# A change to a kernel

A Trainium2 kernel in raw Bass. Each change is traced through the code before it is run; then its result is given, and at the end why.

## The inputs

From the reference program:

~~~python
D_MODEL = 1024
BATCH = 1
SEQ = 512
DEPTH = 2
CTX_LEN = 256
GRID_W = 64
N_MIXERS = 2
N_CONV_LAYERS = (DEPTH + 1) // 2
N_RET_LAYERS = DEPTH // 2
CONV_WIDTH = 31
RET_HEADS = 4
RET_DK = D_MODEL // RET_HEADS
RET_DV = D_MODEL // RET_HEADS
RET_QK = RET_HEADS * RET_DK
RET_V = RET_HEADS * RET_DV
RET_IN = 2 * RET_QK + 3 * RET_V
RET_CHUNK = 128
FFN_DIM = ((8 * D_MODEL // 3 + 127) // 128) * 128
FFN_CONV_WIDTH = 3
ROPE_BASE = 10000.0
NORM_EPS = 1e-6
GN_EPS = 1e-5
kernel_name = "hybrid_conformer_retention_dit"
_drawn_inputs = setup_inputs
def setup_inputs(seed: int = 0) -> dict:
    key = jax.random.key(seed)
    ks = jax.random.split(key, 32)
    f32 = jnp.float32
    d, f = D_MODEL, FFN_DIM
    na, nb = N_CONV_LAYERS, N_RET_LAYERS
    def nrm(k, shape, scale):
        return jax.random.normal(k, shape, f32) * scale
    base_decay = jnp.asarray(np.log(-np.log(1.0 - 2.0 ** (-5.0 - np.arange(RET_HEADS)))), dtype=f32)
    return {
        "x": nrm(ks[0], (BATCH, SEQ, d), 1.0),
        "c": nrm(ks[1], (BATCH, d), 1.0),
        "ctx": nrm(ks[2], (BATCH, CTX_LEN, d), 1.0),
        "c_ctx": nrm(ks[3], (d,), 1.0),
        "ada_w": nrm(ks[4], (DEPTH, d, 6 * d), 0.5 * d ** -0.5),
        "ada_b": nrm(ks[5], (DEPTH, 6 * d), 0.01),
        "norm1_g": 1.0 + nrm(ks[6], (DEPTH, d), 0.02),
        "norm2_g": 1.0 + nrm(ks[7], (DEPTH, d), 0.02),
        "conv_pw1_w": nrm(ks[8], (na, d, 2 * d), d ** -0.5),
        "conv_pw1_b": nrm(ks[9], (na, 2 * d), 0.01),
        "conv_dw_w": nrm(ks[10], (na, CONV_WIDTH, d), CONV_WIDTH ** -0.5),
        "conv_dw_b": nrm(ks[11], (na, d), 0.01),
        "conv_ln_g": 1.0 + nrm(ks[12], (na, d), 0.02),
        "conv_ln_b": nrm(ks[13], (na, d), 0.01),
        "conv_pw2_w": nrm(ks[14], (na, d, d), d ** -0.5),
        "conv_pw2_b": nrm(ks[15], (na, d), 0.01),
        "ret_w_in": nrm(ks[16], (nb, d, RET_IN), d ** -0.5),
        "ret_w_out": nrm(ks[17], (nb, RET_V, d), RET_V ** -0.5),
        "ret_decay_f": base_decay[None, :] + nrm(ks[18], (nb, RET_HEADS), 0.01),
        "ret_decay_b": base_decay[None, :] + nrm(ks[19], (nb, RET_HEADS), 0.01),
        "ret_gn_f": 1.0 + nrm(ks[20], (nb, RET_V), 0.02),
        "ret_gn_b": 1.0 + nrm(ks[21], (nb, RET_V), 0.02),
        "ffn_w_in": nrm(ks[22], (DEPTH, d, 2 * f), d ** -0.5),
        "ffn_dw_w": nrm(ks[23], (DEPTH, FFN_CONV_WIDTH, f), FFN_CONV_WIDTH ** -0.5),
        "ffn_dw_b": nrm(ks[24], (DEPTH, f), 0.01),
        "ffn_w_out": nrm(ks[25], (DEPTH, f, d), f ** -0.5),
        "final_g": 1.0 + nrm(ks[26], (d,), 0.02),
    }
def setup_inputs(seed=0):
    import zlib
    import numpy as np
    out = dict(_drawn_inputs(seed))
    spreads = {}
    factors = {'ada_b': 2.978,
     'norm1_g': 5.068,
     'norm2_g': 6.264,
     'conv_pw1_b': 8.0,
     'conv_dw_b': 8.0,
     'conv_ln_g': 8.0,
     'conv_ln_b': 8.0,
     'conv_pw2_b': 8.0,
     'ret_gn_f': 8.0,
     'ret_gn_b': 8.0,
     'ffn_dw_b': 8.0,
     'final_g': 2.792}
    for name, (base, spread) in spreads.items():
        noise = np.random.default_rng([zlib.crc32(name.encode()), seed]).standard_normal(out[name].shape)
        drawn = base * np.exp(spread * noise) if base else spread * noise
        out[name] = __import__('jax').numpy.asarray(drawn.astype(out[name].dtype))
    for name, factor in factors.items():
        out[name] = (out[name] * factor).astype(out[name].dtype)
    return out
~~~

## The kernel

This version passes the check below. Parts that the changes do not touch are left out, as marked.

~~~python
from contextlib import ExitStack
import concourse.bass as bass
from concourse import mybir
F32 = mybir.dt.float32
F32R = mybir.dt.float32r
ALU = mybir.AluOpType
ACT = mybir.ActivationFunctionType
ds = bass.ds
P = 128
D = 1024
KT = D // P
LAT, CTX = 512, 256
TOK = LAT + CTX
LT, CT = LAT // P, CTX // P
PART = CTX
DEPTH = 2
F = ((8 * D // 3 + 127) // 128) * 128
# ... lines 18 to 27 stand in the diff
NORM_EPS, GN_EPS = 1e-6, 1e-5
CHUNKS = [FT - 16, 8, 8]
RING = 4
PW1, PW2 = 0, KT
FFN0 = PW2 + KT // 2
FFN_BLOCKS = FT + 4 * len(CHUNKS)
RET = FFN0 + FFN_BLOCKS
RET_OUT = RET + 5 * HEADS
# ... lines 36 to 38 left out
NORM_PARTS = [3, 3, 3, 3, 2, 2]
PARTS_BEFORE = [sum(NORM_PARTS[:n]) for n in range(7)]
FULL = KT // 2
# ... lines 42 to 44 left out
S_XT = 0
S_PW1 = S_XT + 12
S_LN = S_PW1 + 2 * KT
# ... lines 48 to 52 left out
S_RET_OUT = S_RET + HEAD_USES * HEADS
# ... lines 54 to 63 left out
def sq_count(norm, u, t=None):
    if u < FULL and t is None:
        return SQ_BEFORE[norm] + u + 1
    at = 0 if norm == 2 and u < FULL else (3 * FULL if norm == 2 else FULL)
    return SQ_BEFORE[norm] + at + FULL * t + u % FULL + 1
def add_count(norm, u, t=None):
    if u < FULL and t is None:
        return ADDS_BEFORE[norm] + u
    if u < FULL:
        return ADDS_BEFORE[norm] + (FULL - 1) * t + u
    return ADDS_BEFORE[norm] + (3 if norm == 2 else 1) * (FULL - 1) + FULL * t + u % FULL + 1
ADA_B = 0
NORM1, NORM2 = 96, 112
PW1_B, DW_B, LN_G, LN_B, PW2_B, FFN_DW_B, FINAL_G, C_COL = 128, 144, 152, 160, 168, 176, 220, 228
# ... lines 78 to 85 stand in the diff
             ffn_w_out, final_g, eye, ages, tri_low, tri_up, rope_row, rope_col, token_cols, out):
    with ExitStack() as stack:
        def sb(name, shape, dt=F32, where=stack):
            return where.enter_context(nc.sbuf_tensor(name, shape, dt))
        def sem(name):
            return stack.enter_context(nc.semaphore(name))
        X = sb("X", [P, KT, TOK])
# ... lines 93 to 97 left out
        rstd = sb("rstd", [P, TOK])
        sq = sb("sq", [P, 2, TOK])
        tmp = sb("tmp", [P, 2, TOK])
        par = sb("par", [P, 768])
# ... lines 102 to 107 left out
        pw2_gb = sb("pw2_gb", [P, KT, 2])
        decay_log = sb("decay_log", [P, 2 * HEADS])
        lgam = sb("lgam", [P, 2 * HEADS])
        ngam = sb("ngam", [P, 2 * HEADS])
        lgam512 = sb("lgam512", [P, 2 * HEADS])
        rrow = sb("rrow", [P, 2, ROWS])
        rcol = sb("rcol", [P, 2, GRID_W])
# ... lines 115 to 127 stand in the diff
            m32 = sb("m32", [P, 2, TOK], F32, ph)
        with ExitStack() as ph:
            y_hi = sb("y_hi", [P, KT, LAT], F32R, ph)
            y_lo = sb("y_lo", [P, KT, LAT], F32R, ph)
            qT = sb("qT", [P, 2, LAT], F32, ph)
            kT = sb("kT", [P, 2, LAT], F32, ph)
            V = sb("V", [P, LT, DH], F32, ph)
            scores = sb("scores", [P, 2, 10 * P], F32, ph)
            state = sb("state", [P, 2, 2, DH], F32, ph)
            decay = sb("decay", [P, 2, LAT], F32, ph)
            iota = sb("iota", [P, LAT], F32, ph)
            tlow = sb("tlow", [P, P], F32, ph)
            tup = sb("tup", [P, P], F32, ph)
            gn_st = sb("gn_st", [P, LT, 6], F32, ph)
            gn_mv = sb("gn_mv", [P, LT, 2], F32, ph)
# ... lines 143 to 148 stand in the diff
        ada_first = [ada[:], w_raw[:].rearrange("p (h k) n -> p h (k n)", h=2).rearrange("p h (k n) -> p h k n", n=GROUP * P),
                     ada_more[:], ada[:]]
        norm_buf = [tmp[:, 0], tmp[:, 1], sq[:, 0], sq[:, 1]]
        q_dec = tmp[:, 0:2, :].rearrange("p a b -> p (a b)")[:, 0:2 * LAT].rearrange("p (a b) -> p a b", a=2)
        rot = tmp[:, 0:2, :].rearrange("p a b -> p (a b)")[:, 2 * LAT:3 * LAT]
        cosd = rstd[:, 0:LAT]
        gate = sq[:, 0:2, :].rearrange("p a b -> p (a b)")[:, 0:LT * DH].rearrange("p (a b) -> p a b", a=LT)
        gn_row = sq[:, 0:2, :].rearrange("p a b -> p (a b)")[:, LT * DH:LT * DH + 2 * DH].rearrange(
            "p (a b) -> p a b", a=2)
        kctx = q_dec.rearrange("p a b -> p (a b)").rearrange("p (d t v) -> p d t v", d=2, t=CT)
        vctx = rot.rearrange("p (t v) -> p t v", t=CT)
        xin = conv[:, :, :].rearrange("p a b -> p (a b)")[:, 0:6 * D].rearrange("p (t d) -> p t d", t=6)
# ... lines 161 to 167 stand in the diff
        unit_done = sem("unit_done")
        slot_read = [sem("slot_read0"), sem("slot_read1")]
        par_rows = sem("par_rows")
        consts_in = sem("consts_in")
        eye_in = sem("eye_in")
        ages_in = sem("ages_in")
        tokens_in = [sem("tokens_in0"), sem("tokens_in1"), sem("tokens_in2")]
# ... lines 175 to 185 left out
        ada_T = sem("ada_T")
        mod_sum = sem("mod_sum")
        mod_ready = sem("mod_ready")
        xT_done = sem("xT_done")
        sq_ready = sem("sq_ready")
        ssq_ready = sem("ssq_ready")
        sq_summed = sem("sq_summed")
# ... lines 193 to 198 stand in the diff
        rstd_ready = sem("rstd_ready")
        scaled = sem("scaled")
        h_hi_ready = sem("h_hi_ready")
        h_lo_ready = sem("h_lo_ready")
        sig_ready = sem("sig_ready")
        tap_done = sem("tap_done")
        mu_summed = sem("mu_summed")
# ... lines 206 to 216 left out
        gn_in = sem("gn_in")
# ... lines 218 to 229 left out
        y_step = sem("y_step")
# ... lines 231 to 235 left out
        LATS, CTXS = slice(0, LAT), slice(LAT, TOK)
        FIRST_CTX = [ps[:, 2, 0:CTX], ps[:, 6, 0:CTX]]
        def part(t):
            return slice(t * PART, (t + 1) * PART)
        def groups(both):
            return [(0, LATS), (1, CTXS)] if both else [(0, LATS)]
        def stat_bank(norm, t):
            bank = (1, 4, 5)[t] if norm < 2 else 6 + (PARTS_BEFORE[norm] + t) % 2
            return ps[:, bank, 0:PART]
# ... lines 245 to 249 left out
        def conv_part(j, t):
            return conv[:, j, t * PART:(t + 1) * PART] if t < 2 else conv[:, j, CTX_OUT:OUTW]
# ... lines 252 to 257 left out
        def _(sp):
            for n, (lo, rows, src) in enumerate([
# ... lines 260 to 263 left out
                    (DW_B, 8, dw_b.rearrange("l (t p) -> (l t) p", p=P)),
# ... lines 265 to 276 left out
                sp.dma_start(prow[r0:r0 + rows, lo // P, :], src).then_inc(par_rows, 16)
                if n == 0:
                    sp.dma_start(ident[:], eye).then_inc(eye_in, 16)
            for dst, src in ((rrow[:], rope_row), (rcol[:], rope_col), (tcol[:], token_cols),
                             (decay_log[:, 0:HEADS], decay_f.to_broadcast([P, HEADS])),
                             (decay_log[:, HEADS:], decay_b.to_broadcast([P, HEADS]))):
                sp.dma_start(dst, src).then_inc(consts_in, 16)
# ... lines 284 to 297 left out
            def load_cols(first, w, n):
                with sp.Fori(0, n // 2) as i:
                    for u in range(4):
                        load(2 * first + 4 * i + u, u, w[:, ds(i * (4 * P) + u * P, P)])
            def load_ffn(first, layer):
                w_in, w_out = ffn_w_in[layer], ffn_w_out[layer]
                f = 0
                for n in CHUNKS:
                    load_pairs(first, w_in[:, f * P:], F, n)
                    load_cols(first + n, w_out[f * P:(f + n) * P, :], 4)
                    first += n + 4
                    f += n
            def load_conv(unit):
                if unit < 2 * KT:
                    col = unit // 2 * P + unit % 2 * D
                    load(unit, unit % RING, pw1_w[0][:, col:col + P])
                else:
                    col = (unit - 2 * KT) * P
                    load(unit, unit % RING, pw2_w[0][:, col:col + P])
# ... lines 317 to 334 left out
            for h in range(HEADS):
                for part in range(5):
                    for u in range(2):
                        unit = 2 * (RET + 5 * h + part) + u
                        load(unit, unit % RING, ret_w_in[0][:, part * D + h * DH + u * P:part * D + h * DH + (u + 1) * P])
            load_cols(RET_OUT, ret_w_out[0], KT // 2)
            load_ffn(FFN1, 1)
            for t in range(2):
                for jj in range(KT // 2):
                    n = 4 * t + jj
                    sp.wait_ge(slot_read[n % 2], (S_OUT + n) // 2 + 1)
# ... lines 346 to 350 left out
        def _(pool):
# ... lines 352 to 355 left out
            for m in range(4):
                for half in range(2):
                    if m == 3:
                        pool.wait_ge(ada_done, half + 1)
                    if m == 0 and half:
                        pool.wait_ge(par_rows, 16 * 16)
                    rows = slice(half * D // 2, (half + 1) * D // 2)
# ... lines 363 to 388 stand in the diff
                return nc.tensor.matmul(o, a, b, start=first, stop=last, skip_group_check=True)
            def slot_free(s, half):
                p = s % 2
                if half is None:
                    half = s // 2
                if not (isinstance(half, int) and half < 1):
                    pe.wait_ge(slot_read[p], half)
            def unit_product(unit, r, kt, src, streams, ready=None, done=unit_done, k0=0, k1=None):
                s_hi, s_lo = src
                pe.wait_ge(lo_ready, unit + 1)
                for n, (o, toks) in enumerate(streams):
# ... lines 400 to 408 left out
            def slot(p, bank):
                return ps[:, 3 * p + bank, :]
            def pair_block(blk, q, s, half, src, both, ready):
                slot_free(s, half)
                for h in range(2):
                    streams = [(slot(s % 2, h), LATS)]
                    if both:
                        streams.append((slot(s % 2, 2)[:, h * CTX:(h + 1) * CTX], CTXS))
                    unit_product(2 * blk + h, 2 * q + h, KT, src, streams, ready)
            def sum_squares(norm, t):
                g = PARTS_BEFORE[norm] + t
                pe.wait_ge(ssq_ready, add_count(norm, KT - 1, t))
                pe.wait_ge(std_ready, g - 1)
                mm(stat_bank(norm, t), mean_of[:], rstd[:, part(t)], True, True).then_inc(sq_summed, 1)
            def sum_tiles(norm, t, n_at, steps, src):
                for n in range(steps):
                    pe.wait_ge(stat_sq, n_at + n + 1)
                    tiles = src(n)
                    for a, tile in enumerate(tiles):
# ... lines 428 to 430 left out
            def first_two(blk, s, kt, src, both, ready):
                streams = [[(ps[:, u, :], LATS)] + ([(FIRST_CTX[u], CTXS)] if both else []) for u in range(2)]
# ... lines 433 to 437 left out
            def out_phase(blk, s, kt, src, both, ready):
                first_two(blk, s, kt, src, both, ready)
                for i in range(2):
                    for u in range(4):
                        if i == 0 and u < 2:
                            continue
                        slot_free(s + u, s // 2 + 2 * i + u // 2)
                        streams = [(slot((s + u) % 2, 0), LATS)] + \
                            ([(slot((s + u) % 2, 2)[:, 0:CTX], CTXS)] if both else [])
                        unit_product(2 * blk + 4 * i + u, u, kt, src, streams, ready)
            def part_slot_free(s, n):
                if n < 2:
                    slot_free(s + n, None)
                elif n >= 6:
                    pe.wait_ge(slot_read[(s + n) % 2], (s + n) // 2 - 2)
# ... lines 453 to 461 left out
            def retention_out(blk, s, norm):
# ... lines 463 to 465 left out
                pe.wait_ge(y_lo_ready, 2 * (HEADS - 1))
# ... lines 467 to 470 left out
                pe.wait_ge(y_lo_ready, 2 * HEADS)
# ... lines 472 to 484 left out
            def ada_products(m):
                if not isinstance(m, int) or m:
                    pe.wait_ge(ada_row_ready, m)
                first = isinstance(m, int) and m < 4
# ... lines 489 to 536 left out
            def pw1_body(i):
                for q in range(2):
                    b = 2 * i + q
                    pe.wait_ge(slot_read[0], b + S_PW1 // 2)
# ... lines 541 to 562 left out
            for j in range(KT):
# ... lines 564 to 568 left out
                pe.wait_ge(conv_ready, j + 1)
# ... lines 570 to 633 left out
            def transposes(h):
                pe.wait_ge(y_step, 3 * (h + 1))
# ... lines 636 to 639 left out
            def context_state(h, s):
                slot_free(s + 3, None)
                pe.wait_ge(slot_read[0], (s + 2) // 2 + 1)
# ... lines 643 to 649 left out
            for h in range(HEADS):
# ... lines 651 to 669 left out
                if h == 0:
                    pe.wait_ge(h_lo_ready, h_at + 3 * KT)
# ... lines 672 to 687 left out
                for d in range(2):
# ... lines 689 to 694 left out
                    for i in range(LT):
                        o = ps[:, 3 + i // 2, (i % 2) * DH:(i % 2 + 1) * DH]
                        js = range(0, i + 1) if d == 0 else range(i, LT)
                        for n, j in enumerate(js):
                            at = sum((LT - a) if d == 0 else (a + 1) for a in range(j)) + (i - j if d == 0 else i)
# ... lines 700 to 718 left out
        def _(act):
            A = nc.scalar.activation
            def split_hi(unit, r):
# ... lines 722 to 727 left out
                A(w_hi[:, r, :], w_raw[:, r, :], ACT.Copy).then_inc(hi_ready, 1)
            def split_hi_at(base, i, off):
# ... lines 730 to 734 left out
                A(w_hi[:, unit % RING, :], w_raw[:, unit % RING, :], ACT.Copy).then_inc(hi_ready, 1)
            def bank(p, b):
                return ps[:, 3 * p + b, :]
            def square(norm, u, w, t=None):
# ... lines 739 to 742 left out
                elif u >= 3:
                    act.wait_ge(ssq_ready, add_count(norm, u - 2, t))
                A((rstd if u == 0 else sq[:, u % 2])[:, cols], X[:, u, cols], ACT.Square).then_inc(sq_ready, 1)
            def root(norm, t):
                act.wait_ge(sq_summed, PARTS_BEFORE[norm] + t + 1)
                A(rstd[:, part(t)], stat_bank(norm, t), ACT.Sqrt, bias=eps[:, 0:1]).then_inc(std_ready, 1)
            def norm_hi(norm, t, tiles):
                n_at = KT * (PARTS_BEFORE[norm] + t)
                def hi(j):
                    b = norm_buf[j % 4][:, part(t)]
                    if norm == 1:
                        act.wait_ge(modulated, KT * t + j + 1)
                        A(H_hi[:, j, part(t)], b, ACT.Copy).then_inc(h_hi_ready, 1)
                    else:
                        A(H_hi[:, j, part(t)], b, ACT.Identity, bias=shift(norm, t, j)).then_inc(h_hi_ready, 1)
                for n, j in enumerate(tiles):
                    act.wait_ge(scaled, n_at + j + 1)
                    if norm != 1:
                        hi(j)
                        continue
                    b = norm_buf[j % 4][:, part(t)]
                    A(b, b, ACT.Silu, scale=par[:, LN_G + j:LN_G + j + 1], bias=par[:, LN_B + j:LN_B + j + 1]) \
                        .then_inc(modulated, 1)
                    if n:
                        hi(tiles[n - 1])
                if norm == 1 and tiles:
                    hi(tiles[-1])
            def ada_copy(m):
# ... lines 771 to 773 left out
                A(ada_row(m), ps[:, 6, :], ACT.Copy).then_inc(ada_row_ready, 1)
# ... lines 775 to 780 left out
            for v in range(2):
                A(silu_c[:, :, v], par[:, C_COL + 8 * v:C_COL + 8 * v + 8], ACT.Silu).then_inc(silu_c_ready, 1)
            def token_squares(t):
                for jj in range(KT // 2):
                    s = S_XT + 4 * t + jj
                    act.wait_ge(slot_read[s % 2], s // 2 + 1)
                    if jj >= 2:
                        act.wait_ge(stat_used, 3 * t + jj - 1)
                    A(first_squares(t, jj), X[:, 2 * jj:2 * jj + 2, part(t)], ACT.Square).then_inc(stat_sq, 1)
# ... lines 790 to 796 left out
            ada_copy(1)
            split_hi(0, 0)
            split_hi(1, 1)
            ada_copy(2)
            split_hi(2, 2)
            ada_copy(3)
# ... lines 803 to 821 stand in the diff
                split_hi(2 * b + 4, (2 * b + 4) % RING)
                act.wait_ge(unit_done, 2 * b + 2)
                bias = par[:, PW1_B + KT + b:PW1_B + KT + b + 1]
# ... lines 825 to 831 stand in the diff
            def center_squares(t):
                for j in range(KT):
                    if t == 0 or j < KT - 1:
                        act.wait_ge(centered, (0, 8, 15)[t] + j + 1)
                    else:
                        act.wait_ge(slot_read[t - 1], S_LN // 2 + 1)
                    if j >= 4:
                        act.wait_ge(stat_used, 9 + 7 * t + j - 3)
                    A(norm_buf[j % 4][:, part(t)], conv_part(j, t), ACT.Square).then_inc(stat_sq, 1)
# ... lines 841 to 847 left out
            def gated(p, both, gates, bias=None, lat=None, ctx=None):
                for m, toks in groups(both):
                    if m == 0:
                        src = bank(p, 0) if lat is None else ps[:, lat, :]
                    else:
                        src = bank(p, 2)[:, 0:CTX] if ctx is None else ctx
                    a = A(tmp[:, p, toks], src, ACT.Identity,
                          scale=gates[m], bias=0.0 if bias is None else bias[m])
                a.then_inc(slot_read[p], 1)
            def gated_part(p, b, t, gates, bias=None):
                A(tmp[:, p, part(t)], bank(p, b)[:, 0:PART], ACT.Identity, scale=gates[t // 2],
                  bias=0.0 if bias is None else bias[t // 2]).then_inc(slot_read[p], 1)
# ... lines 860 to 869 left out
            def by_parts(unit, first, s, x_at, e0, parts, layer, gate_at, norm, done_at, beside, bias=False):
                for t in range(parts):
                    for i in range(4):
                        u, n = first + i, 4 * t + i
# ... lines 874 to 882 left out
                        gated_part(p, n // 2 % 3, t, g, [pw2_gb[:, u, m:m + 1] for m in range(2)] if bias else None)
# ... lines 884 to 890 left out
                        if t == parts - 1 and (i < 3 or first == 0):
# ... lines 892 to 927 left out
            def ffn(blk, s, layer, both, x_at):
                f = 0
                for c_no, n in enumerate(CHUNKS):
                    act.wait_ge(x_updated, x_at)
                    def pairs(i):
                        for q in range(2):
# ... lines 934 to 946 left out
                            A(tmp[:, q, 0:w], tmp[:, q, 0:w], ACT.Silu).then_inc(g_silu, 1)
                            act.wait_ge(slot_read[q], i + (s // 2 + 1))
                            A(mid_hi[:, ds(2 * i + q, 1), 0:w], m32[:, q:q + 1, 0:w], ACT.Copy).then_inc(mid_hi_ready, 1)
# ... lines 950 to 962 left out
            A(ngam[:], decay_log[:], ACT.Exp).then_inc(lg_step, 1)
            act.wait_ge(lg_step, 2)
            for h in range(HEADS):
                for d in range(2):
                    A(zeta[:, h, d, :], tcol[:, 2 + 2 * d:4 + 2 * d], ACT.Exp,
                      scale=lgam[:, HEADS * d + h:HEADS * d + h + 1]).then_inc(zeta_ready, 1)
            def y_parts(h):
                act.wait_ge(yT_done, h + 1)
                for f in range(2):
                    A(y_hi[:, 2 * h + f, :], ps[:, 6 + f, :], ACT.Copy).then_inc(y_hi_ready, 1)
            for h in range(HEADS):
# ... lines 974 to 980 left out
                A(decay[:, 1, :], decay[:, 1, :], ACT.Exp, scale=ngam[:, ab[1]]).then_inc(decay_exp, 1)
# ... lines 982 to 989 left out
                A(vctx.rearrange("p a b -> p (a b)"), ps[:, 2, :], ACT.Copy).then_inc(slot_read[0], 1)
# ... lines 991 to 993 left out
                A(state[:].rearrange("p d f v -> p (d f v)"), ps[:, 3:5, :].rearrange("p a b -> p (a b)"),
                  ACT.Copy).then_inc(slot_read[1], 1)
                act.wait_ge(score_read, LT * (h + 1))
                A(decay[:, 0, :], iota[:], ACT.Exp, scale=lgam[:, ab[0]], bias=lgam[:, ab[0]])
                A(decay[:, 1, :], iota[:], ACT.Exp, scale=ngam[:, ab[1]], bias=lgam512[:, ab[1]]).then_inc(decay_exp, 1)
                for d in range(2):
                    act.wait_ge(unit_done, 2 * (blk + 3 + d) + 2)
                    if 2 * h + d >= 1:
                        act.wait_ge(y_step, 3 * h + d)
                    A(gate.rearrange("p a b -> p (a b)"), ps[:, 0:2, :].rearrange("p a b -> p (a b)"), ACT.Silu) \
                        .then_inc(slot_read[0], 1)
# ... lines 1005 to 1011 left out
                    A(gn_mv[:, :, 1], gn_mv[:, :, 1], ACT.Sqrt, bias=eps[:, 1:2]).then_inc(gn_std, 1)
# ... lines 1013 to 1015 left out
            for n in range(8):
# ... lines 1017 to 1021 left out
                A(otok[:, 2 * t:2 * t + 2, 2 * jj * P:2 * (jj + 1) * P],
                  bank(p, 0).rearrange("p (t n) -> p t n", t=2), ACT.Copy).then_inc(slot_read[p], 1)
        @block.vector
        def _(dve):
            v = nc.vector
            def bank(p, b):
                return ps[:, 3 * p + b, :]
# ... lines 1029 to 1034 left out
            def recip(norm, t):
                g = PARTS_BEFORE[norm] + t
                dve.wait_ge(std_ready, g + 1)
                v.reciprocal(rstd[:, part(t)], rstd[:, part(t)]).then_inc(rstd_ready, 1)
                dve.wait_ge(rstd_ready, g + 1)
            def add_squares(norm, u, w, t=None):
# ... lines 1041 to 1045 left out
                v.tensor_tensor(rstd[:, cols], rstd[:, cols], sq[:, u % 2, cols], ALU.add).then_inc(ssq_ready, 1)
            def norm_scale(norm, t, tiles):
                for j in tiles:
                    b = norm_buf[j % 4][:, part(t)]
                    if j >= 4:
                        dve.wait_ge(h_lo_ready, KT * (PARTS_BEFORE[norm] + t) + j - 3)
# ... lines 1052 to 1058 left out
            def norm_lo(norm, t, tiles):
                for j in tiles:
                    dve.wait_ge(h_hi_ready, KT * (PARTS_BEFORE[norm] + t) + j + 1)
                    dst, b, hi = H_lo[:, j, part(t)], norm_buf[j % 4][:, part(t)], H_hi[:, j, part(t)].bitcast(F32)
                    if norm == 1:
                        o = v.tensor_tensor(dst, b, hi, ALU.subtract)
                    else:
                        o = v.scalar_tensor_tensor(dst, b, shift(norm, t, j), hi, ALU.add, ALU.subtract)
                    o.then_inc(h_lo_ready, 1)
# ... lines 1068 to 1073 left out
            def two(ap):
                return ap.unsqueeze(2).to_broadcast([P, ap.shape[1], 2])
            def ada_sum(m, layer, g):
                dve.wait_ge(ada_T, m + 1)
                v.tensor_reduce(mod[:, layer, GROUP * g:GROUP * (g + 1), :],
                                ps[:, 7, :].rearrange("p (t j c) -> p t c j", j=4, c=32)[:, :, 0:2, :],
                                mybir.AxisListType.X, ALU.add).then_inc(mod_sum, 1)
            def modulation(m, layer, t0, t1, at):
                dve.wait_ge(mod_sum, m + 1)
                v.tensor_tensor(mod[:, layer, t0:t1, :], mod[:, layer, t0:t1, :],
                                two(par[:, ADA_B + 48 * layer + t0:ADA_B + 48 * layer + t1]), ALU.add) \
                    .then_inc(mod_ready, 1)
                at += 1
                dve.wait_ge(mod_ready, at)
                for sub, (col, g) in enumerate(((8, NORM1), (32, NORM2))):
                    if t0 <= col < t1:
                        v.scalar_tensor_tensor(gain[:, layer, sub], mod[:, layer, col:col + KT, :], 1.0,
                                               two(par[:, g + KT * layer:g + KT * (layer + 1)]), ALU.add, ALU.mult) \
                            .then_inc(mod_ready, 1)
            for t in range(3):
                if t == 2:
                    dve.wait_ge(par_T, 1)
                    v.tensor_copy(par[:, 0:244], ps[:, 6, 0:244])
                    v.tensor_copy(par[:, 256:504], ps[:, 6, 256:504])
                    for layer in range(DEPTH):
                        o = v.tensor_copy(par[:, FFN_DW_W + P * layer:FFN_DW_W + P * layer + 66],
                                          ps[:, 7, P * layer:P * layer + 66])
                    o.then_inc(par_ready, 1)
                for jj in range(KT // 2):
                    s = S_XT + 4 * t + jj
                    dve.wait_ge(xT_done, s + 1)
                    v.tensor_copy(X[:, 2 * jj:2 * jj + 2, part(t)], bank(s % 2, 0).rearrange("p (a n) -> p a n", a=2)) \
                        .then_inc(slot_read[s % 2], 1)
            for p in range(2):
                dve.wait_ge(slot_read[p], S_PW1 // 2)
# ... lines 1109 to 1115 left out
            split_lo(1, 1)
            ada_sum(2, 0, 2)
            split_lo(2, 2)
            ada_sum(3, 0, 3)
            modulation(3, 0, 0, 16, 0)
            dve.wait_ge(mod_ready, 2)
            for t in range(3):
# ... lines 1123 to 1150 stand in the diff
                dve.wait_ge(sig_ready, b + 1)
# ... lines 1152 to 1167 stand in the diff
            v.tensor_tensor(pw2_gb[:], mod[:, 0, 16:24, :], two(par[:, PW2_B:PW2_B + KT]), ALU.mult) \
                .then_inc(mod_ready, 1)
            def center(t):
                for j in range(KT):
                    last = j == KT - 1
                    mean = bank(0, 0)[:, part(t)] if t < 2 else bank(0, 2)[:, 0:PART]
                    v.tensor_tensor(conv_part(j, t), conv_part(j, t), mean, ALU.subtract) \
                        .then_inc(slot_read[t - 1] if last and t else centered, 1)
# ... lines 1176 to 1180 left out
            dve.wait_ge(slot_read[0], S_LN // 2 + 1)
            dve.wait_ge(slot_read[1], S_LN // 2 + 1)
# ... lines 1183 to 1186 left out
            def residual(s, x_at, i, u, both, col):
                w = TOK if both else LAT
                p = (s + u) % 2
                if isinstance(i, int) and i == 0:
                    dve.wait_ge(slot_read[p], (s + u) // 2 + 1)
                else:
                    dve.wait_ge(slot_read[p], 2 * i + ((s + u) // 2 + 1))
                row = X[:, col, 0:w]
                if not isinstance(col, int):
                    row = row.rearrange("p a b -> p (a b)")
                v.tensor_tensor(row, row, tmp[:, p, 0:w], ALU.add).then_inc(x_updated, 1)
            def residual_part(s, x_at, e, u, t):
                p = (s + e) % 2
                dve.wait_ge(slot_read[p], (s + e) // 2 + 1)
                v.tensor_tensor(X[:, u, part(t)], X[:, u, part(t)], tmp[:, p, part(t)], ALU.add).then_inc(x_updated, 1)
# ... lines 1202 to 1207 left out
            def by_parts(unit, first, s, x_at, e0, parts, norm, before, after):
                for t in range(parts):
                    for i in range(4):
                        u, e = first + i, e0 + 4 * t + i
# ... lines 1212 to 1222 left out
                        if t == parts - 1 and (i < 2 or first == 0):
                            split_lo(unit + 4 + i, i)
                if first:
# ... lines 1226 to 1284 left out
            def ffn(blk, s, layer, both, x_at):
# ... lines 1286 to 1288 left out
                for c_no, n in enumerate(CHUNKS):
                    def pairs(i):
                        for q in range(2):
# ... lines 1292 to 1299 left out
                            for b, t0, m in streams:
                                v.scalar_tensor_tensor(t[:, t0 + 1:t0 + m], b[:, 0:m - 1], wt[0], t[:, t0 + 1:t0 + m],
                                                       ALU.mult, ALU.add).then_inc(g_taps, 1)
                            for n_s, (b, t0, m) in enumerate(streams):
                                dve.wait_ge(g_taps, 2 * steps * i + (t_at + n_s + 1))
                                v.scalar_tensor_tensor(t[:, t0:t0 + m - 1], b[:, 1:m], wt[1], t[:, t0:t0 + m - 1],
                                                       ALU.mult, ALU.add).then_inc(g_taps, 1)
# ... lines 1307 to 1310 left out
                            o.then_inc(slot_read[q], 1)
# ... lines 1312 to 1329 left out
            v.tensor_scalar(lgam[:], ngam[:], -1.0, None, ALU.mult).then_inc(lg_step, 1)
            def grid(ap, parts=slice(0, P)):
                return ap[parts].rearrange("p (r c) -> p r c", c=GRID_W)
            def rotate(p, dst, scale, n, frees=None):
                for f in range(2):
# ... lines 1335 to 1342 left out
                    v.scalar_tensor_tensor(grid(cosd), grid(src), scale, cs[0], ALU.mult, ALU.mult).then_inc(rot_step, 1)
                    for a in range(2):
                        to, frm = slice(64 * a, 64 * a + 64), slice(64 - 64 * a, 128 - 64 * a)
                        o = v.scalar_tensor_tensor(grid(rot, to), grid(src, frm), scale, cs[1][to], ALU.mult, ALU.mult)
                        if f == 1 and a == 1 and frees is not None:
                            o.then_inc(slot_read[p], 1)
                            dve.wait_ge(slot_read[p], frees)
# ... lines 1350 to 1352 left out
                    v.tensor_tensor(dst[:, f, :], cosd, rot, ALU.add).then_inc(rot_step, 1)
            def y_parts(h):
                dve.wait_ge(y_hi_ready, 2 * h + 2)
                for f in range(2):
                    v.tensor_tensor(y_lo[:, 2 * h + f, :], ps[:, 6 + f, :], y_hi[:, 2 * h + f, :].bitcast(F32),
                                    ALU.subtract).then_inc(y_lo_ready, 1)
            for h in range(HEADS):
# ... lines 1360 to 1363 left out
                if h == 0:
                    dve.wait_ge(ages_in, 16 * 3)
                if h:
                    dve.wait_ge(qdec_ready, 2 * h)
                v.tensor_scalar(decay[:, 0, :], iota[:], tcol[:, 0:1], 0.0, ALU.subtract, ALU.max).then_inc(age_ready, 1)
                v.tensor_scalar(decay[:, 1, :], iota[:], tcol[:, 1:2], 0.0, ALU.subtract, ALU.min).then_inc(age_ready, 1)
# ... lines 1370 to 1383 left out
                if h == 0:
                    dve.wait_ge(zeta_ready, 2 * HEADS)
# ... lines 1386 to 1390 left out
                o.then_inc(slot_read[1], 1)
                split_lo(u + 7, (u + 7) % RING)
                split_lo(u + 8, (u + 8) % RING)
                for j in range(LT):
# ... lines 1395 to 1401 left out
                    v.tensor_tensor(scores[:, 1, at1:at1 + (j + 1) * P], b[:, 0:(j + 1) * P],
                                    decay[:, 1, LAT - (j + 1) * P:], ALU.mult).then_inc(score_read, 1)
# ... lines 1404 to 1408 left out
                for d in range(2):
# ... lines 1410 to 1416 left out
                    dve.wait_ge(slot_read[0], (s + 4 + 2 * d) // 2 + 1)
                    dve.wait_ge(gn_in, 32 * (h + 1))
# ... lines 1419 to 1421 left out
                    if n:
                        dve.wait_ge(y_step, 3 * h + d)
# ... lines 1424 to 1434 left out
                    dst = y_tok if d == 0 else q_dec.rearrange("p a b -> p (a b)").rearrange("p (t v) -> p t v", t=LT)
# ... lines 1436 to 1438 left out
                    o.then_inc(slot_read[1], 1)
                    dve.wait_ge(slot_read[1], (s + 5 + 2 * d) // 2 + 1)
                    dve.wait_ge(gate_ready, n + 1)
                    if d == 0:
                        v.tensor_tensor(y_tok, y_tok, gate, ALU.mult).then_inc(y_step, 1)
                    else:
                        v.tensor_tensor(dst, dst, gate, ALU.mult).then_inc(y_step, 1)
                        dve.wait_ge(y_step, 3 * h + 2)
                        v.tensor_tensor(y_tok, y_tok, dst, ALU.add).then_inc(y_step, 1)
# ... lines 1448 to 1457 left out
def shape_constants():
# ... lines 1459 to 1467 left out
    col = np.stack([p, p + LAT - P, CTX - 1 - p, CTX - 1 - P - p, p, p + P], axis=1).astype(f)
# ... lines 1469 to 1491 left out
~~~

## The check

Each version is built for the chip and then run in the instruction-level simulator with its race detector on. The run must end, and the outputs must be finite and agree with the reference within bounds. A version can fail by a data race, a semaphore race, a deadlock, NaN or inf, wrong values, a read of memory that it has not written, or a refusal by the build. The simulator fills memory that was never written with NaN and refuses most reads of bytes that still belong to an earlier tile.

## Change 1, to the kernel above

~~~diff
--- before.py
+++ after.py
@@ -18,10 +18,13 @@
 FT = F // P
 TAPS = 31
 PAD = TAPS // 2
-CTX_PAD = PAD + LAT + PAD
-PADW = CTX_PAD + CTX + PAD
-CTX_OUT = LAT + PAD
+CTX_PAD = PAD + LAT + PAD + 1
+CTX_OUT = CTX_PAD - PAD
 OUTW = CTX_OUT + CTX
+HALF = OUTW // 2
+PHASE = 408
+PADW = 2 * (PHASE + 1)
+QW = HALF + PAD
 HEADS, DH = 4, 256
 GRID_W = 64
 ROWS = LAT // GRID_W
@@ -78,8 +81,11 @@
 DW_W = 256
 FFN_DW_W = 512
 GROUP = 4
-DVE_TAPS = 19
-ACT_TAPS = TAPS - DVE_TAPS
+EVEN_TAPS, ODD_TAPS = (TAPS + 1) // 2, TAPS // 2
+DVE_EVEN = 12
+ACT_EVEN = EVEN_TAPS - DVE_EVEN
+PRODS = ODD_TAPS + ACT_EVEN
+DVE_STEPS = DVE_EVEN + EVEN_TAPS
 PROD_RING = 4
 def backbone(nc, x, c, ctx_tok, c_ctx, ada_w, ada_b, norm1_g, norm2_g, pw1_w, pw1_b, dw_w, dw_b, ln_g, ln_b,
              pw2_w, pw2_b, ret_w_in, ret_w_out, decay_f, decay_b, gn_f, gn_b, ffn_w_in, ffn_dw_w, ffn_dw_b,
@@ -115,13 +121,18 @@
         tcol = sb("tcol", [P, 6])
         zeta = sb("zeta", [P, HEADS, 2, CT])
         with ExitStack() as ph:
-            conv = sb("conv", [P, KT, OUTW + 1], F32, ph)
+            conv = sb("conv", [P, KT, OUTW], F32, ph)
             ada = sb("ada", [P, 2, KT // 2, GROUP * P], F32, ph)
             ada_row0 = sb("ada_row0", [P, GROUP * P], F32, ph)
             with ExitStack() as start:
                 ada_more = sb("ada_more", [P, 2, KT // 2, GROUP * P], F32, start)
-            prod = sb("prod", [P, PROD_RING, OUTW + 1], F32, ph)
-            tap_row = sb("tap_row", [P, 2, OUTW + 1], F32, ph)
+            prod = sb("prod", [P, PROD_RING, HALF + 1], F32, ph)
+            odd_row = sb("odd_row", [P, 2, HALF + 1], F32, ph)
+            even_row = sb("even_row", [P, 2, HALF + 1], F32, ph)
+            tap_even = sb("tap_even", [P, 2, HALF + 1], F32, ph)
+            tap_sum = sb("tap_sum", [P, 2, HALF], F32, ph)
+            both_phases = sb("both_phases", [P, QW], F32, ph)
+            sum_w = sb("sum_w", [P, EVEN_TAPS * KT], F32, ph)
         with ExitStack() as ph:
             mid_hi = sb("mid_hi", [P, 8, TOK], F32R, ph)
             mid_lo = sb("mid_lo", [P, 8, TOK], F32R, ph)
@@ -143,6 +154,14 @@
         y_tok = qT[:].rearrange("p f t -> p (f t)").rearrange("p (t v) -> p t v", t=LT)
         flat_tmp, flat_sq = (a[:].rearrange("p a b -> p (a b)") for a in (tmp, sq))
         upad = [flat_tmp[:, 0:PADW], flat_sq[:, 0:PADW]]
+        def phases(b):
+            return upad[b % 2].rearrange("p (f m) -> p f m", f=2)
+        def odd_in(b, k, n):
+            return upad[b % 2][:, k:k + n]
+        def even_in(b, k, n):
+            return upad[b % 2][:, PHASE + k:PHASE + k + n]
+        def conv_rows(b):
+            return conv[:, b, :].rearrange("p (m f) -> p f m", f=2)
         def ada_row(m):
             beside = not isinstance(m, int) or 4 <= m <= 20
             return flat_tmp[:, 2 * TOK - GROUP * P:] if beside else ada_row0[:]
@@ -161,7 +180,7 @@
         prow = tmp[:, :, :].rearrange("p a b -> p (a b)")[:, 0:768].rearrange("p (a b) -> p a b", b=P)
         otok = conv[:, :, :].rearrange("p a b -> p (a b)")[:, 0:LT * D].rearrange("p (t d) -> p t d", t=LT)
         ps = stack.enter_context(nc.psum_tensor("ps", [P, 8, 512], F32))
-        tap_acc = ps[:, 3:5, :].rearrange("p a b -> p (a b)")[:, 0:OUTW]
+        sum_acc, even_acc = ps[:, 3, 0:HALF], ps[:, 4, 0:HALF + 1]
         raw_ready = [sem(f"raw_ready{r}") for r in range(RING)]
         hi_ready = sem("hi_ready")
         lo_ready = sem("lo_ready")
@@ -193,6 +212,11 @@
         modulated = sem("modulated")
         padded = sem("padded")
         prod_ready = sem("prod_ready")
+        even_ready = sem("even_ready")
+        even_added = sem("even_added")
+        row_step = sem("row_step")
+        sum_w_ready = sem("sum_w_ready")
+        both_ready = sem("both_ready")
         prod_added = sem("prod_added")
         conv_ready = sem("conv_ready")
         std_ready = sem("std_ready")
@@ -363,26 +387,30 @@
                     pool.dma_start(ada_first[m][:, half], ada_w[0][rows, m * GROUP * P:(m + 1) * GROUP * P]
                                    .rearrange("(k p) n -> p k n", p=P)).then_inc(ada_first_in[m], 16)
             for b in range(KT):
-                row = conv[:, b, 0:OUTW]
-                for n in range(1, ACT_TAPS):
-                    at = (ACT_TAPS - 1) * b + n - 1
-                    pool.wait_ge(prod_ready, ACT_TAPS * b + n + 1)
+                p = b % 2
+                for n in range(2, PRODS):
+                    at = (PRODS - 2) * b + n - 2
+                    pool.wait_ge(prod_ready, PRODS * b + n + 1)
                     if at:
                         pool.wait_ge(prod_added, at)
-                    nc.gpsimd.tensor_tensor(row, row, prod[:, at % PROD_RING, 0:OUTW], ALU.add).then_inc(prod_added, 1)
-                pool.wait_ge(prod_added, (ACT_TAPS - 1) * (b + 1))
+                    odd = n < ODD_TAPS + 1
+                    row = odd_row[:, p, 0:HALF] if odd else even_row[:, p, :]
+                    w = HALF if odd else HALF + 1
+                    nc.gpsimd.tensor_tensor(row, row, prod[:, at % PROD_RING, 0:w], ALU.add).then_inc(prod_added, 1)
+                pool.wait_ge(prod_added, (PRODS - 2) * (b + 1))
+                pool.wait_ge(even_ready, b + 1)
+                nc.gpsimd.tensor_tensor(even_row[:, p, :], even_row[:, p, :], tap_even[:, p, :], ALU.add) \
+                    .then_inc(row_step, 1)
+                pool.wait_ge(row_step, 3 * b + 1)
+                nc.gpsimd.tensor_tensor(conv_rows(b)[:, 0, :], even_row[:, p, 0:HALF], odd_row[:, p, 0:HALF], ALU.add) \
+                    .then_inc(row_step, 1)
+                pool.wait_ge(row_step, 3 * b + 2)
+                nc.gpsimd.tensor_tensor(odd_row[:, p, 0:HALF], odd_row[:, p, 0:HALF], even_row[:, p, 1:HALF + 1], ALU.add) \
+                    .then_inc(row_step, 1)
+                pool.wait_ge(row_step, 3 * b + 3)
                 pool.wait_ge(slot_read[1], S_PW1 // 2 + b + 1)
-                nc.gpsimd.tensor_tensor(row, row, tap_row[:, b % 2, 0:OUTW], ALU.add).then_inc(conv_ready, 1)
-            for h in range(HEADS):
-                if h == 0:
-                    pool.wait_ge(h_lo_ready, KT * PARTS_BEFORE[4])
-                    for dst, src in ((iota, ages), (tlow, tri_low), (tup, tri_up)):
-                        pool.dma_start(dst[:], src).then_inc(ages_in, 16)
-                else:
-                    pool.wait_ge(y_step, 3 * h)
-                for n, g in enumerate((gn_f, gn_b)):
-                    pool.dma_start(gn_row[:, n, :], g[:, h * DH:(h + 1) * DH].to_broadcast([P, DH])) \
-                        .then_inc(gn_in, 16)
+                nc.gpsimd.tensor_tensor(conv_rows(b)[:, 1, :], tap_sum[:, p, :], odd_row[:, p, 0:HALF], ALU.subtract) \
+                    .then_inc(conv_ready, 1)
         @block.tensor
         def _(pe):
             def mm(o, a, b, first, last):
@@ -803,19 +831,28 @@
             for t in range(3):
                 norm_hi(0, t, range(KT))
             act.wait_ge(h_lo_ready, 3 * KT)
-            def products(b, ns):
+            def products(b):
                 act.wait_ge(slot_read[0], S_PW1 // 2 + b + 1)
-                for n in ns:
-                    k = DVE_TAPS + n
-                    at = (ACT_TAPS - 1) * b + n - 1
-                    if n == 0:
-                        dst = conv[:, b, 0:OUTW]
+                if b >= 2:
+                    act.wait_ge(conv_ready, b - 1)
+                for n in range(PRODS):
+                    at = (PRODS - 2) * b + n - 2
+                    odd = n == 0 or 2 <= n < ODD_TAPS + 1
+                    j = (n if n == 0 else n - 1) if odd else DVE_EVEN + (0 if n == 1 else n - ODD_TAPS)
+                    col = DW_W + KT * (2 * j + (1 if odd else 0)) + b
+                    w = par[:, col:col + 1]
+                    frm = odd_in(b, j, HALF) if odd else even_in(b, j, HALF + 1)
+                    if n < 2:
+                        dst = odd_row[:, b % 2, 0:HALF] if odd else even_row[:, b % 2, :]
                     else:
-                        dst = prod[:, at % PROD_RING, 0:OUTW]
+                        dst = prod[:, at % PROD_RING, 0:HALF if odd else HALF + 1]
                         if at >= PROD_RING:
                             act.wait_ge(prod_added, at - PROD_RING + 1)
-                    w = par[:, DW_W + KT * k + b:DW_W + KT * k + b + 1]
-                    A(dst, upad[b % 2][:, k:k + OUTW], ACT.Copy, scale=w).then_inc(prod_ready, 1)
+                    if n == 0:
+                        a = A(dst, frm, ACT.Identity, scale=w, bias=par[:, DW_B + b:DW_B + b + 1])
+                    else:
+                        a = A(dst, frm, ACT.Copy, scale=w)
+                    a.then_inc(prod_ready, 1)
             for b in range(KT):
                 split_hi(2 * b + 3, (2 * b + 3) % RING)
                 ada_copy(2 * b + 4)
@@ -825,7 +862,7 @@
                 A(rstd[:, LATS], bank(0, 1), ACT.Sigmoid, bias=bias)
                 A(rstd[:, CTXS], bank(0, 2)[:, CTX:], ACT.Sigmoid, bias=bias).then_inc(sig_ready, 1)
                 ada_copy(2 * b + 5)
-                products(b, range(ACT_TAPS))
+                products(b)
             ada_copy(20)
             split_hi(2 * PW2 + 3, 3)
             ada_copy(21)
@@ -1123,28 +1160,54 @@
                 normed(0, t)
             dve.wait_ge(h_lo_ready, 3 * KT)
             for b in upad:
-                for lo, hi in ((0, PAD), (PAD + LAT, CTX_PAD), (CTX_PAD + CTX, PADW)):
-                    o = v.memset(b[:, lo:hi], 0.0)
+                for lo, hi in ((0, PAD // 2), (PAD // 2 + LAT // 2, CTX_PAD // 2), (CTX_PAD // 2 + CTX // 2, PHASE + 1)):
+                    o = v.memset(b.rearrange("p (f m) -> p f m", f=2)[:, :, lo:hi], 0.0)
             o.then_inc(padded, 1)
-            def taps(b, ks):
-                for k in ks:
-                    n = b * (DVE_TAPS - 1) + k
-                    w = par[:, DW_W + KT * k + b:DW_W + KT * k + b + 1]
-                    if n:
-                        dve.wait_ge(tap_done, n)
-                    if k == 0:
-                        o = v.tensor_scalar(tap_acc, upad[b % 2][:, 0:OUTW], w, par[:, DW_B + b:DW_B + b + 1],
-                                            ALU.mult, ALU.add)
-                    elif k < DVE_TAPS - 1:
-                        o = v.scalar_tensor_tensor(tap_acc, upad[b % 2][:, k:k + OUTW], w, tap_acc, ALU.mult, ALU.add)
-                    else:
-                        if b >= 2:
-                            dve.wait_ge(conv_ready, b - 1)
-                        v.scalar_tensor_tensor(tap_row[:, b % 2, 0:OUTW], upad[b % 2][:, k:k + OUTW], w, tap_acc,
-                                               ALU.mult, ALU.add).then_inc(slot_read[1], 1)
-                        dve.wait_ge(slot_read[1], S_PW1 // 2 + b + 1)
-                        continue
-                    o.then_inc(tap_done, 1)
+            pairs = par[:, DW_W:DW_W + 2 * ODD_TAPS * KT].rearrange("p (j f b) -> p j f b", f=2, b=KT)
+            v.tensor_tensor(sum_w[:, 0:ODD_TAPS * KT].rearrange("p (j b) -> p j b", b=KT), pairs[:, :, 0, :], pairs[:, :, 1, :],
+                            ALU.add).then_inc(sum_w_ready, 1)
+            v.tensor_scalar(sum_w[:, ODD_TAPS * KT:], par[:, DW_B:DW_B + KT], 2.0, None, ALU.mult).then_inc(sum_w_ready, 1)
+            def sum_done(b, j):
+                return (DVE_STEPS - 2) * b + (2 * j + 1 if j < DVE_EVEN else DVE_EVEN + j)
+            def even_done(b, j):
+                return (DVE_STEPS - 2) * b + 2 * j + 2
+            def sum_tap(b, j):
+                frm = both_phases[:, j:j + HALF]
+                if j < ODD_TAPS:
+                    w = sum_w[:, KT * j + b:KT * j + b + 1]
+                else:
+                    w = par[:, DW_W + KT * 2 * j + b:DW_W + KT * 2 * j + b + 1]
+                if j:
+                    dve.wait_ge(tap_done, sum_done(b, j - 1))
+                if j == 0:
+                    v.tensor_scalar(sum_acc, frm, w, sum_w[:, ODD_TAPS * KT + b:ODD_TAPS * KT + b + 1],
+                                    ALU.mult, ALU.add).then_inc(tap_done, 1)
+                elif j < EVEN_TAPS - 1:
+                    v.scalar_tensor_tensor(sum_acc, frm, w, sum_acc, ALU.mult, ALU.add).then_inc(tap_done, 1)
+                else:
+                    if b >= 2:
+                        dve.wait_ge(conv_ready, b - 1)
+                    v.scalar_tensor_tensor(tap_sum[:, b % 2, :], frm, w, sum_acc, ALU.mult, ALU.add)                         .then_inc(slot_read[1], 1)
+                    dve.wait_ge(slot_read[1], S_PW1 // 2 + b + 1)
+            def even_tap(b, j):
+                frm = even_in(b, j, HALF + 1)
+                w = par[:, DW_W + KT * 2 * j + b:DW_W + KT * 2 * j + b + 1]
+                if j:
+                    dve.wait_ge(tap_done, even_done(b, j - 1))
+                if j == 0:
+                    v.tensor_scalar(even_acc, frm, w, None, ALU.mult).then_inc(tap_done, 1)
+                elif j < DVE_EVEN - 1:
+                    v.scalar_tensor_tensor(even_acc, frm, w, even_acc, ALU.mult, ALU.add).then_inc(tap_done, 1)
+                else:
+                    if b >= 2:
+                        dve.wait_ge(conv_ready, b - 1)
+                    v.scalar_tensor_tensor(tap_even[:, b % 2, :], frm, w, even_acc, ALU.mult, ALU.add)                         .then_inc(even_ready, 1)
+                    dve.wait_ge(even_ready, b + 1)
+            def taps(b, js):
+                for j in js:
+                    sum_tap(b, j)
+                    if j < DVE_EVEN:
+                        even_tap(b, j)
             for b in range(KT):
                 split_lo(2 * b + 3, (2 * b + 3) % RING)
                 split_lo(2 * b + 4, (2 * b + 4) % RING)
@@ -1152,16 +1215,26 @@
                 if b == 0:
                     dve.wait_ge(padded, 1)
                 if b >= 2:
-                    dve.wait_ge(prod_ready, ACT_TAPS * (b - 1))
+                    dve.wait_ge(prod_ready, PRODS * (b - 1))
                 bias = par[:, PW1_B + b:PW1_B + b + 1]
-                v.scalar_tensor_tensor(upad[b % 2][:, PAD:PAD + LAT], bank(0, 0), bias, rstd[:, LATS], ALU.add, ALU.mult)
-                v.scalar_tensor_tensor(upad[b % 2][:, CTX_PAD:CTX_PAD + CTX], bank(0, 2)[:, 0:CTX], bias, rstd[:, CTXS],
+                ctx_g = bank(0, 2)[:, 0:CTX]
+                def in_phases(ap):
+                    return ap.rearrange("p (m f) -> p m f", f=2)
+                def out_phases(first, n):
+                    return phases(b)[:, :, first // 2:first // 2 + n // 2].rearrange("p f m -> p m f")
+                v.scalar_tensor_tensor(out_phases(PAD, LAT), in_phases(bank(0, 0)), bias, in_phases(rstd[:, LATS]),
+                                       ALU.add, ALU.mult)
+                v.scalar_tensor_tensor(out_phases(CTX_PAD, CTX), in_phases(ctx_g), bias, in_phases(rstd[:, CTXS]),
                                        ALU.add, ALU.mult).then_inc(slot_read[0], 1)
                 dve.wait_ge(slot_read[0], S_PW1 // 2 + b + 1)
+                if b == 0:
+                    dve.wait_ge(sum_w_ready, 2)
+                v.tensor_tensor(both_phases[:], phases(b)[:, 0, 0:QW], phases(b)[:, 1, 0:QW], ALU.add).then_inc(both_ready, 1)
+                dve.wait_ge(both_ready, b + 1)
                 ada_sum(4 + 2 * b, 0, 4 + b)
-                taps(b, range(12))
+                taps(b, range(8))
                 ada_sum(5 + 2 * b, 1, b)
-                taps(b, range(12, DVE_TAPS))
+                taps(b, range(8, EVEN_TAPS))
             ada_sum(20, 1, 8)
             split_lo(2 * PW2 + 3, 3)
             modulation(18, 0, 16, 48, 2)
~~~

### Trace

**Step 1. The diff, in order.**
- Constants: CTX_PAD = 543, CTX_OUT = 528, OUTW = 784, HALF = 392, PHASE = 408, PADW = 818, QW = 407.
- Taps: EVEN_TAPS = 16, ODD_TAPS = 15, DVE_EVEN = 12, ACT_EVEN = 4, PRODS = 19, DVE_STEPS = 28.
- SBUF: `conv` loses its spare column. `prod` shrinks, `tap_row` goes, and `odd_row`, `even_row`, `tap_even`, `tap_sum`, `both_phases`, `sum_w` arrive.
- Views: `phases`, `odd_in`, `even_in`, `conv_rows`.
- PSUM: `sum_acc` in bank 3, `even_acc` in bank 4, replacing `tap_acc`.
- Semaphores: `even_ready`, `even_added`, `row_step`, `sum_w_ready`, `both_ready`.
- Pool: new sum loop with three row steps and a subtraction. The whole `for h in range(HEADS)` block after it is deleted.
- Scalar: `products(b)` writes odd and even products.
- Vector: phase memsets, `sum_w`, `sum_tap`, `even_tap`, phase-split GLU writes, `both_phases`.

**Step 2. Is the polyphase indexing right?** `out_phases(15, 512)` puts token t at phase t%2, column 7 + t//2. So phase 0[m] is u[2m+1] and phase 1[m] is u[2m+2]. `even_in` starts at 408+k, which is phase 1[k-1] = u[2k]; element 408 is phase 0's last column, zeroed by the range ending at PHASE+1 = 409. Context lands in columns 271..398. Zeros cover [0,7), [263,271), [399,409). The largest read is j = 15: 408+15+393 = 816, inside 818. For `both_phases`, 15+392 = 407 = QW. Every byte read has been written.

**Step 3. Is the algebra right?** The sum row is Σ(w[2j]+w[2j+1])(O[m+j]+E[m+j+1]) + 2·bias. The pool subtracts odd_row[m], holding one bias, and even_row[m+1]. That leaves Σw[2j]O[m+j] + Σw[2j+1]E[m+j+1] + bias, the odd output. The even output is even_row[m] + odd_row[m], one bias. Tap j = 15 has no odd partner and uses par directly. Values are correct, and output 528 centres on u[543], the first context token.

**Step 4. Product order and ring.** n=0 is odd j=0, n=1 is even j=12, n=2..15 are odd j=1..14, n=16..18 are even j=13..15. The pool's `odd = n < ODD_TAPS + 1` gives the same split, with the same widths 392 and 393. Slots: `at` = 17b+n-2; for b=0, n=6, at=4 waits `prod_added` 1, which releases slot 0. For b=7, n=18, at=135 waits 132. The pool's first add of b waits `prod_ready` 19b+3, so both initial rows are complete. Reuse of `odd_row`/`even_row` at b=2 waits `conv_ready` 1, incremented after b=0's last reads.

**Step 5. Do the Vector counts hold?** Each b adds 26 to `tap_done`. Sum j gives 2j+1 and even j gives 2j+2 up to even 10 = 22; sum 11 = 23; even 11 goes to `even_ready`; sum 12 = 24 and sum 14 = 26, matching `DVE_EVEN + j`. At b=1, sum 0 gives 27 and sum 1 waits 27. Both accumulators' last reads are waited on (`even_ready`, `slot_read[1]`) before the next b. Middle trip b=4: upad slot 0 waits `prod_ready` 57, all products of b=0..2, and Vector's own reads of b=2 have been waited on too. `sum_w` is waited at 2, its exact number of increments, and `both_ready` at b+1.

**Step 6. Pool row steps.** `row_step` is 3b+1, 3b+2, 3b+3, each waited before the next instruction. The Trainium skill's GPSIMD reference says that consecutive Pool instructions are no barrier between cores; here the waits supply the order. `tap_sum` is covered by `slot_read[1]` at 6+b+1. `even_added` is unused, which is harmless.

**Step 7. Operands and space.** Each fused tap has one PSUM input (`sum_acc` or `even_acc`) beside an SBUF one, and PSUM writes are fp32. The split GLU reads the PSUM bank as one input and rstd from SBUF as the other. The pool touches only SBUF. The tap buffers go from 4704 to 5249 floats, and the phase to 6272+4096+512+5249 = 16129. The retention phase holds 16672, so the peak does not move. The `start` area holds `ada_more`, 4096 floats, which `prod` through most of `tap_sum` overlay; Vector has passed `ada_sum(2, 0, 2)`, which waits on m=2's transposed result, before these writes, and Scalar's products follow `h_lo_ready` 24.

**Step 8. What did the deleted pool block carry?** It held `pool.wait_ge(h_lo_ready, KT * PARTS_BEFORE[4])`, then three DMAs into iota, tlow, tup with `.then_inc(ages_in, 16)`, and per head two DMAs into `gn_row` with `.then_inc(gn_in, 16)`, behind `pool.wait_ge(y_step, 3 * h)`. Is the block re-added elsewhere? No plus line in any hunk names `ages_in`, `gn_in`, iota, tlow or gn_row. The hunk header (-363,26 +387,30) agrees with the lines counted, ten of the 26 being this block, so it is truly gone.

**Step 9. Who waits?** Vector still has `if h == 0: dve.wait_ge(ages_in, 16 * 3)`. The old block gave 3 × 16 = 48, precisely that threshold. It also has `dve.wait_ge(gn_in, 32 * (h + 1))`; the block gave 2 × 16 per head, again exact. Could an omitted line increment them? Omitted lines are unchanged, and the exact counts leave no room for another producer. After the change `ages_in` stays 0.

**Step 10. What follows?** Vector stops at head 0 before computing `decay`. The score product that increments `score_read` comes later on that queue, so Scalar's `act.wait_ge(score_read, LT * (h + 1))` for h=0 never passes. `y_step` is never raised, so Tensor's `pe.wait_ge(y_step, 3 * (h + 1))` stays blocked too, and the output stage is not reached. The visible Vector read of iota follows the blocked wait, so unwritten bytes are not met first there.

**Step 11. Weighing.** The convolution rewrite closes on values, counts, operands and space. The missing DMA producers are certain on every schedule: the forecast is a hang at `ages_in >= 48`, with `gn_in` a second one behind it. An earlier race in lines not shown is possible but nothing printed points to one.

Verdict before the run: it deadlocks (chance of passing: 3 in 100).

### Result

The version deadlocked.

~~~text
DeadlockException: Deadlock detected!
simulate(): machine quiescent with 19 timeline(s) still parked — deadlock:
  core 0 I-11179: parked on SemWait { wait: SyncWait { sync_type: semaphore, id: 169, ant_name: Some("age_ready"), wait_mode: sem_ge_imm, wait_value: Some(2), wait_reg: None }, receive_overhead_ns: 8 }
  core 0 I-13842: parked on SemWait { wait: SyncWait { sync_type: semaphore, id: 112, ant_name: Some("ages_in"), wait_mode: sem_ge_imm, wait_value: Some(48), wait_reg: None }, receive_overhead_ns: 7 }
[cut]
~~~

## Trying a fix

Steps 8 and 9 found this fault: the message shows `ages_in` parked at 48, and a wait for `age_ready` at 2 parked as well, which `decay` never raises. The rest of the message is cut. A repair has to restore the deleted Pool block, producers of `ages_in` and `gn_in`, after the convolution loop.

~~~diff
--- before.py
+++ after.py
@@ -412,4 +412,14 @@
                 nc.gpsimd.tensor_tensor(conv_rows(b)[:, 1, :], tap_sum[:, p, :], odd_row[:, p, 0:HALF], ALU.subtract) \
                     .then_inc(conv_ready, 1)
+            for h in range(HEADS):
+                if h == 0:
+                    pool.wait_ge(h_lo_ready, KT * PARTS_BEFORE[4])
+                    for dst, src in ((iota, ages), (tlow, tri_low), (tup, tri_up)):
+                        pool.dma_start(dst[:], src).then_inc(ages_in, 16)
+                else:
+                    pool.wait_ge(y_step, 3 * h)
+                for n, g in enumerate((gn_f, gn_b)):
+                    pool.dma_start(gn_row[:, n, :], g[:, h * DH:(h + 1) * DH].to_broadcast([P, DH])) \
+                        .then_inc(gn_in, 16)
         @block.tensor
         def _(pe):
~~~

The restored block gives `ages_in` its 48 and `gn_in` its 32 per head, under the same waits as in the passing version, so both Vector waits are met. It adds no SBUF and no new count. The remaining risk is a second fault in the retention phase or in wrong convolution values, which the deadlock hid; steps 2 to 7 found the indexing, counts and space sound, so a pass is likely. Chance of passing: 85 in 100.

The patched version passed the check.

The pass confirms that the restored Pool block supplies both `ages_in` and `gn_in`, and that no second fault in the retention phase or the convolution values stops the check. The patched version was not run on a chip. The patch cures the fault: the constants are loaded again under their former waits. It gives up no part of the convolution rewrite and adds no order that the starting kernel lacked.

## Why change 1 failed

A wait whose increments no instruction makes never passes. That follows from the code, and the run confirms it. The Trainium skill's page on debugging hangs lists an unsatisfiable set of semaphore waits as a cause of kernel hangs. Before the change, the Pool block behind the convolution loop made exactly the increments that Vector waits for. Dropping the waits instead would leave the constants unwritten. A chip would hang too (not run).

The trace in hindsight. Steps 8 and 9 decided it. Step 7 is false where it says `ada_more` is overlaid by "`prod` through most of `tap_sum`". The buffers before `tap_sum` take 1572 + 3 × 786 = 3930 floats, so at most 166 of its 784 fall within the 4096. Step 9 inferred from exact counts that left-out lines hold no other producer. A wait for at least a count would also allow more increments, so the counts alone do not prove it; the parked `ages_in` wait confirms that the left-out lines do not supply its 48. The `gn_in` wait was not reached in the failing run, and the patched version meets it. The patched version keeps the convolution rewrite, so that rewrite passes the simulator's check of values and races.

To carry over. When a change removes a block of instructions, list every semaphore that block incremented and look for waits that remain on any engine, comparing their thresholds with the increments that are still made.
